# A change to a kernel

A Trainium2 kernel in Tile. Each change is traced through the code before it is run; then its result is given, and at the end why.

## The inputs

From the reference program:

~~~python
D_MODEL = 1024
BATCH = 1
SEQ = 128
DEPTH = 2
DEC_BATCH = 1
DEC_SEQ = 512
PAST_LEN = 256
GRID_W = 64
HEAD_DIM = 64
H_RWKV = 4
H_NA = 4
H_GQA = 8
H_GQA_KV = 2
GQA_GROUP = H_GQA // H_GQA_KV
W_RWKV = H_RWKV * HEAD_DIM
W_NA = H_NA * HEAD_DIM
W_GQA = H_GQA * HEAD_DIM
W_GQA_KV = H_GQA_KV * HEAD_DIM
LORA_W = 64
LORA_A = 64
LORA_G = 128
SHORT_CONV = 3
RWKV_IN = 3 * W_RWKV + 2 * LORA_W + 2 * LORA_A + LORA_G
NA_IN = 3 * W_NA
GQA_IN = W_GQA + 2 * W_GQA_KV
D_IN = RWKV_IN + NA_IN + GQA_IN
NA_ROWS = 8
NA_COLS = 16
Q_BLOCK = 128
ROPE_BASE = 10000.0
ROPE_FREQ = HEAD_DIM // 4
D_FF = ((8 * D_MODEL + 3 * 256 - 1) // (3 * 256)) * 256
DEEPNORM_ALPHA = (2 * DEPTH) ** 0.25
DEEPNORM_BETA = (8 * DEPTH) ** -0.25
LN_EPS = 1e-5
RMS_EPS = 1e-6
GN_EPS = 64e-5
NEG_INF = -1e30
kernel_name = 'hybrid_rwkv7_natten_gqa_diffusion_step'
~~~

The reference program's inputs, by name, type and shape:

~~~text
x_prompt: float32 [1, 128, 1024]
x_sample: float32 [1, 512, 1024]
state_rwkv: float32 [1, 2, 2, 4, 64, 64]
cache_na_k: float32 [1, 2, 256, 4, 64]
cache_na_v: float32 [1, 2, 256, 4, 64]
cache_gqa_k: float32 [1, 2, 256, 2, 64]
cache_gqa_v: float32 [1, 2, 256, 2, 64]
c: float32 [1, 1024]
c_ctx: float32 [1024]
w_mod: float32 [2, 1024, 6144]
b_mod: float32 [2, 6144]
w_in: float32 [2, 1024, 2688]
rwkv_conv: float32 [2, 3, 1152]
rwkv_w0: float32 [2, 2, 256]
rwkv_w2: float32 [2, 2, 64, 256]
rwkv_a0: float32 [2, 2, 256]
rwkv_a2: float32 [2, 2, 64, 256]
rwkv_g2: float32 [2, 128, 256]
rwkv_k_k: float32 [2, 256]
rwkv_k_a: float32 [2, 256]
rwkv_r_k: float32 [2, 4, 64]
rwkv_lnx_w: float32 [2, 256]
rwkv_lnx_b: float32 [2, 256]
na_rpb: float32 [2, 4, 15, 31]
gqa_q_norm: float32 [2, 64]
gqa_k_norm: float32 [2, 64]
w_out: float32 [2, 1024, 1024]
ln1_w: float32 [2, 1024]
ln1_b: float32 [2, 1024]
w_ffn_in: float32 [2, 1024, 5632]
w_ffn_out: float32 [2, 2816, 1024]
ln2_w: float32 [2, 1024]
ln2_b: float32 [2, 1024]
~~~

## The kernel

This version passes the check below. Parts that the changes do not touch are left out, as marked.

~~~python
import itertools
import math
import types
import concourse.bass as bass
import concourse.tile as tile
from concourse import mybir
F32 = mybir.dt.float32
F32R = mybir.dt.float32r
AF = mybir.ActivationFunctionType
ALU = mybir.AluOpType
AX = mybir.AxisListType
PSUM = bass.MemoryType.PSUM
DRAM = bass.MemoryType.DRAM
P = 128
L = 2
D = 1024
KT = D // P
NCTX = 128
NLAT = 512
NT = NCTX + NLAT
NCH = 320
FF = 2816
FT = FF // P
PARTS = ((0, 8), (8, 7), (15, 7))
ALPHA = (2 * L) ** 0.25
E0 = math.exp(-0.5)
CH = 64
# ... lines 28 to 30 left out
PAD, RW, RP = 16, 64, 80
MP = 4 * (16 * CH + 16)
# ... lines 33 to 47 left out
def bc(ap, axis, n):
    a = ap.unsqueeze(axis)
    shape = list(a.shape)
    shape[axis] = n
    return a.broadcast_to(shape)
class Tensor:
    def __init__(self, eng):
        self.eng, self.now = eng, 0.0
    def matmul(self, out, lhsT, rhs, **kw):
        n = math.prod(out.shape[1:])
        if lhsT.dtype == F32R:
            self.now += n / 2400
        else:
            self.now += (max(n, 100) if out.shape[0] > CH else max(n, 80) * 0.55) / 600
        self.eng.matmul(out, lhsT, rhs, **kw)
# ... lines 63 to 74 stand in the diff
        return ap.bitcast(F32)
    def consts(self):
        nc, I = self.nc, self.I
        cp = self.cp
        self.ident = cp.tile([P, P], F32, name="ident")
        nc.scalar.dma_start(self.ident, I["ident"])
# ... lines 81 to 104 left out
        for l in range(L):
            t = cp.tile([P, PPN], F32, name=f"pp{l}")
            nc.scalar.dma_start(t, I["pp"][l])
            self.pp.append(t)
# ... lines 109 to 112 left out
    def zero_scratch(self):
# ... lines 114 to 116 left out
        self.xd, self.td = [], []
        for i in range(8):
            for lst, nm in ((self.xd, "xd"), (self.td, "td")):
# ... lines 120 to 155 left out
    def mod_block(self, l, j, c, w):
        nc = self.nc
        for i in range(2):
            o = w if i else self.t([P, D], "modx", mybir.dt.bfloat16)
            nc.vector.tensor_tensor_reduce(o, w, c[:, i], 1.0, self.par(l, "b_mod", j), ALU.mult, ALU.add, self.modT[l][:, j, i:i + 1])
    def mod(self, j0, n, pool, bufs=2, width=4 * P):
        nc = self.nc
        ps = self.psum("pv")
        w0, nb = j0 * P, n // 2 * P
        for k in range(KT):
# ... lines 166 to 168 left out
            for j in range(2):
                self.te.matmul(ps[32 * j:32 * j + 32, 0:nb], self.cst[:, k].rearrange("p a b -> p (a b)"),
# ... lines 171 to 175 left out
        pt = self.psum("pv")
        for b in range(n // 2):
            self.te.transpose(pt[:, b * CH:(b + 1) * CH], sb[:, b * P:(b + 1) * P], self.ident[0:CH, 0:CH])
        src = pt[:, 0:n // 2 * CH].rearrange("p (b j w r) -> p b j w r", j=2, w=2, r=16)
        for w in range(2):
            nc.vector.tensor_tensor(
                self.modT[0][:, j0:j0 + n, w].rearrange("p (j b) -> p b j", j=2),
                src[:, :, :, w, 0],
                self.par(0, "b_mod", j0, n).rearrange("p (j b) -> p b j", j=2), ALU.add)
    def coefs(self, l, which, ln):
# ... lines 186 to 190 left out
        nc.vector.tensor_scalar(A, sc, 1.0, None, ALU.add)
        if ln is None:
            nc.vector.tensor_copy(B, sh)
            return A, B
        w, b = ln
        nc.vector.tensor_tensor(B, A, bc(b, 2, 2), ALU.mult)
        nc.vector.tensor_tensor(B, B, sh, ALU.add)
        nc.vector.tensor_tensor(A, A, bc(w, 2, 2), ALU.mult)
# ... lines 199 to 213 stand in the diff
                self.step(t)
    def drain(self, *tasks):
        for t in tasks:
            while t in self.tasks:
# ... lines 218 to 224 stand in the diff
        if scale == 1.0:
            self.nc.scalar.copy(hi, src)
            self.nc.vector.tensor_tensor(lo, src, self.r32(hi), ALU.subtract)
        else:
# ... lines 229 to 236 stand in the diff
    def head_spread(self, ps, v, blocks):
        for col, t0, a, n in blocks:
            for h in range(2):
                self.te.matmul(ps[h * CH:(h + 1) * CH, a:a + n], v[t0:t0 + n, col + h:col + h + 1].broadcast_to([n, CH]),
                               self.ident[t0:t0 + n, t0:t0 + n], start=True, stop=True, skip_group_check=True)
    def weights(self, dram, n=1024, tag="w", dst=None):
        nc = self.nc
        pool, bufs = (self.wp, 2) if tag == "w" else (self.bp, 2)
        hi, lo = dst or (pool.tile([P, n], F32R, name=tag + p, tag=tag + p, bufs=bufs) for p in ("hi", "lo"))
        raw = self.wp.tile([P, n], F32, name="wraw", tag="wraw", bufs=2)
        nc.sync.dma_start(raw, dram)
        with self.tc.high_priority(offset=50):
            self.split(raw, hi, lo)
        return hi, lo
    def mm3(self, out, wh, wl, xh, xl, first, last):
        nc = self.nc
        self.te.matmul(out, wh, xh, start=first, stop=False)
        self.te.matmul(out, wh, xl, start=False, stop=False)
        self.te.matmul(out, wl, xh, start=False, stop=last)
    def run(self):
        tc, nc, I, O = self.tc, self.nc, self.I, self.O
        from contextlib import ExitStack
        with ExitStack() as es:
            self.cp = es.enter_context(tc.tile_pool(name="cp", bufs=1))
            self.tp = es.enter_context(tc.tile_pool(name="tp", bufs=1))
            self.dp = es.enter_context(tc.tile_pool(name="dp", bufs=1, space=DRAM))
            self.pp_pool = es.enter_context(tc.tile_pool(name="ps", bufs=1, space=PSUM))
            self.lnS, self.lnQ = [None] * 2, [None] * 2
            self.tasks, self.begun, self.te = [], None, Tensor(self.nc.tensor)
            self.xres = self.dp.tile([P, KT, NT], F32, name="xres")
            self.open_act(0)
            self.open_tmp(0)
            with tc.tile_pool(name="mod0", bufs=1, reuse_waits="tile") as mp:
# ... lines 270 to 285 left out
    def first_input(self, pool):
        nc, I = self.nc, self.I
        SK = 2
        with self.tc.high_priority(offset=200):
            c = self.silu_rows(pool, True)
        ws, xs, wm, shifts = [], [], {}, []
        def load(k):
# ... lines 293 to 301 left out
            xs.append(pool.tile([P, NT], F32, name=f"x{k}"))
# ... lines 303 to 330 left out
    def layer(self, l):
        tc, nc, I, O = self.tc, self.nc, self.I, self.O
        with tc.tile_pool(name=f"big{l}", bufs=1, reuse_waits="tile") as bp:
            self.bp = bp
            self.proj_all(l)
            with tc.tile_pool(name=f"out{l}", bufs=1, reuse_waits="tile") as op:
# ... lines 337 to 339 left out
        with tc.tile_pool(name=f"ffn{l}", bufs=1, reuse_waits="tile") as bp:
# ... lines 341 to 345 left out
    def proj(self, l, mts):
        ws = [self.weights(self.I["w_in_f"][l, mt]) for mt in mts]
        pair = [self.psum("s2") for _ in mts] if len(mts) < 3 else None
        for c in range(2):
            xh, xl = self.xm[c]
            for i, (hi, lo) in enumerate(ws):
                if pair:
                    ps = pair[i][:, c * 512:c * 512 + NCH]
                else:
                    ps = self.psum("rw")[:, :NCH] if c == 0 else self.psum("s2")[:, :NCH]
                for k in range(KT):
                    s = slice(k * P, (k + 1) * P)
                    self.mm3(ps, hi[:, s], lo[:, s], xh[:, k, :], xl[:, k, :], k == 0, k == KT - 1)
# ... lines 359 to 361 left out
    def proj_all(self, l):
        tc, nc, I, O, bp = self.tc, self.nc, self.I, self.O, self.bp
# ... lines 364 to 368 left out
        if l == 0:
            mods = self.spawn(itertools.chain(*(self.mod(j, 4, self.tpool) for j in (16, 20))))
# ... lines 371 to 376 left out
        if l == 0:
            self.drain(mods)
            mods = self.spawn(itertools.chain(*(self.mod(j, 4, self.tpool) for j in (24, 28, 32, 36))))
        for slot in range(2):
            self.spawn(self.rwkv_slot(l, slot, bp)).ready += 40.0 * slot
# ... lines 382 to 385 left out
            self.drain(mods)
        self.close_act()
    def mixing(self, l, op):
        self.op = op
        with self.tc.tile_pool(name=f"at{l}", bufs=2, side="right", reuse_waits="tile") as at:
            self.at = at
# ... lines 392 to 398 stand in the diff
        s2 = self.psum("s2")
        self.acc = [s2[:, i * 512:i * 512 + NCH] for i in range(2)]
        for ks in (KORD[:6], KORD[6:]):
            for k in ks:
                for c in range(2):
                    self.split(self.out[k][0][:, c * NCH:(c + 1) * NCH], *(x[:, k, :] for x in self.xm[c]))
            for k in ks:
                for (hi, lo), ps in zip(ws, self.acc):
                    self.mm_k(ps, hi, lo, 0, k, KORD)
                    with self.tc.high_priority(offset=HQ):
                        self.tick()
            with self.tc.high_priority(offset=HQ):
                self.weave()
    def rwkv_slot(self, l, slot, pool):
        def new():
            if not self.jobs[slot]:
                return None, None
            key, stages = self.rwkv_job(l, *self.jobs[slot].pop(0), slot, pool)
            return (key, stages), self.spawn(next(stages), 1)
        cur, feats = new()
        while cur:
            (ft, hb, d), stages = cur
            while feats in self.tasks:
                yield max(feats.ready - self.te.now, 0.1)
            yield from next(stages)
            yield from next(stages)
            states, (cur, feats) = next(stages), new()
            yield from states
            half = hb if d == 0 else 1 - hb
            if not self.first("end", ft, half):
                self.spawn(self.rwkv_end(l, ft, half), 1)
    def conv(self, l, mts):
        nc = self.nc
        xs = {}
        for i, c, ps in self.proj(l, mts) if self.begun is None else self.begun:
# ... lines 434 to 452 left out
    def rwkv_begin(self, l):
        nc, I, bp, f = self.nc, self.I, self.bp, self.f
# ... lines 455 to 457 left out
        self.rw, self.out, self.pre, self.fresh, self.made = {}, {}, {}, set(), [0, 0]
        self.jobs = [[(ft, slot, d) for ft in range(2) for d in range(2)] for slot in range(2)]
        for n in ("w2", "a2", "g2"):
            self.rw[n] = bp.tile([P, 256], F32, name=n)
            nc.gpsimd.dma_start(self.rw[n], I[n][l])
        st = bp.tile([P, 2, 2, CH], F32, name="st")
# ... lines 464 to 470 left out
        self.rw.update(hb=hb, mka=mka)
        ps, self.kk = self.psum("rw"), []
        for ft in range(2):
# ... lines 474 to 483 left out
        for ft in range(2):
# ... lines 485 to 491 left out
        rk = self.tp.tile([P, P], F32, name="rk", tag="rk", bufs=1)
# ... lines 493 to 510 left out
        while self.pre[ft] in self.tasks:
            yield 1.0
        o, bonus, gate = self.out[ft][0][:, s], self.out[ft][1][:, s], f[4 + ft][:, s]
        ps = self.psum("rw")
# ... lines 515 to 519 left out
        ps = self.psum("rw")
# ... lines 521 to 525 left out
        ps = self.psum("rw")
# ... lines 527 to 532 left out
    def first(self, *key):
        new = key not in self.fresh
# ... lines 535 to 538 left out
    def rwkv_job(self, l, ft, hb, d, slot, pool):
        nc, I, O, f = self.nc, self.I, self.O, self.f
# ... lines 541 to 600 left out
        def products():
# ... lines 602 to 605 left out
            md = self.dp.tile([H5, 2, MP], F32, name="md", tag="md", bufs=4)
# ... lines 607 to 699 left out
        def states():
# ... lines 701 to 748 left out
            elif (d, hb) == (1, 1):
                seqs = (range(0, 3), "lat"), (range(3, 5), "ctx")
            else:
                seqs = (range(0, 5), "lat"),
            for seq, kind in seqs:
                if kind == "ctx":
                    nc.gpsimd.memset(ST[:, seq[0], :], 0.0)
                else:
                    while hb == 1 and (ft, d) not in self.fresh:
                        yield 1.2675
                    nc.gpsimd.tensor_copy(ST[:, seq[0], :], self.carry[ft, d])
                for c in seq:
                    end = c == seq[-1]
                    if end and kind == "lat" and hb == 1:
                        break
                    if not end:
# ... lines 765 to 767 left out
                    ps = self.psum("rw")
                    for h in range(2):
                        self.te.matmul(ps[hs[h], 0:CH], G[hs[h], c, :], ST[hs[h], c, :], start=True, stop=True, skip_group_check=True)
                    nc.vector.scalar_tensor_tensor(U[:, c, :], ST[:, c, :], W[:, c:c + 1], U[:, c, :], ALU.mult, ALU.add)
                    nc.vector.tensor_tensor(nxt, U[:, c, :], ps[:, 0:CH], ALU.add)
                    if end and kind == "ctx":
                        nc.gpsimd.dma_start(O["state"][l, d, ft], nxt)
                    elif end:
                        self.fresh.add((ft, d))
                    yield 0.78
            ps = self.psum("rw")
            for c in range(H5):
                o = slice(c * CH, (c + 1) * CH)
                for h in range(2):
                    self.te.matmul(ps[hs[h], o], ST[hs[h], c, :], RHO[hs[h], c, :], start=True, stop=True, skip_group_check=True)
            nc.vector.tensor_tensor(out, out, ps[:, :NCH], ALU.add)
            yield 0.4875
        return (ft, hb, d), iter((features(), products(), inverse(), states()))
    def bias_rows(self, l):
# ... lines 787 to 789 left out
        nc.sync.dma_start(rp[:, PAD:PAD + 31], self.I["rpb"][l])
        self.rpx = self.dp.tile([60 * 16 * (RP - 1) + 16 + RP], F32, name=f"rpx{l}")
        b = self.rpx[0:1]
        nc.sync.dma_start(bass.AP(tensor=b.tensor, offset=b.offset, ap=[[16 * (RP - 1), 60], [RP, 16], [1, RW]]), bc(rp[:, :], 1, 16))
    def load_attn(self, l):
        nc, I, at = self.nc, self.I, self.at
        self.nvc = at.tile([P, 2, 256], F32, name="nvc", bufs=1)
        nc.gpsimd.dma_start(self.nvc, I["c_na_v"][l])
        self.gvc = at.tile([P, 2, P], F32, name="gvc", bufs=1)
        nc.gpsimd.dma_start(self.gvc, I["c_g_v"][l])
        self.left, self.got, self.hurry = [4] * 6, set(), False
        self.units_ = self.units(l)
        self.loader = self.spawn(self.loads(l), 3)
    def na_values(self, l, ft):
        nc = self.nc
        vw = self.vw[ft] = self.at.tile([P, 4, 2, P], F32, name="vw", tag="vw", bufs=1)
        vr = self.vd.rearrange("(r c) f -> r c f", c=64)[:, :, ft * P:(ft + 1) * P]
        for j in range(4):
            for hf in range(2):
                nc.sync.dma_start(vw[:, j, hf, :], vr[hf * 4:hf * 4 + 4, NA_LO[j]:NA_LO[j] + NA_N, :])
            yield 0.7
    def na_bias(self, l, hd):
        if hd % 2 == 0:
            self.braw[hd // 2] = self.at.tile([P, 2, 8, 48], F32, name="braw", tag="vw", bufs=1)
        raw = self.braw[hd // 2][:, hd % 2]
        b = self.rpx[0:1]
        off = hd * 15 * 16 * (RP - 1) + PAD + 15 - 16
        self.nc.sync.dma_start(raw, bass.AP(tensor=b.tensor, offset=b.offset + off, ap=[[RP - 1, P], [16 * (RP - 1), 8], [1, 48]]))
    def na_masked(self, hd, j):
        bias = self.bias[hd, j] = self.at.tile([P, 8, NA_N], F32, name="bias", bufs=8)
        o = NA_LO[j] - 16 * j + 16
        self.nc.gpsimd.tensor_tensor(bias, self.braw[hd // 2][:, hd % 2, :, o:o + NA_N], bc(self.nmask[:, j * NA_N:(j + 1) * NA_N], 1, 8), ALU.add)
    def loads(self, l):
        self.ks, self.qs, self.vw, self.braw, self.bias = {}, {}, {}, {}, {}
        def after(*g):
            while not self.hurry and any(self.left[i] for i in g):
                yield 1.0
        def na(ft):
            for h in range(2):
                self.na_bias(l, 2 * ft + h)
                yield 1.0
            for h in range(2):
                self.qs[ft, h] = self.stacked(self.nqd[ft], h, "qs", NLAT, 4)
                yield 1.3
                yield from self.doubled(self.nkd[ft], h, (0, 2 * ft + h))
# ... lines 835 to 839 left out
        def gqa(kv, m):
            if m == 0:
                yield from self.doubled(self.gkd, kv, (1, kv))
            for u in range(2):
                self.qs[2 + 2 * kv + m, u] = self.stacked(self.gqd[2 * m + u], kv, "qs", NLAT, 4)
                yield 1.0
        for n, (g, need) in enumerate(((0, ()), (2, ()), (3, (0,)), (1, (0, 2)), (4, (3,)), (5, (1,)))):
            yield from after(*need)
            yield from na(g) if g < 2 else gqa((g - 2) // 2, g % 2)
            self.got.add(g)
    def need(self, g):
        self.hurry = True
        while g not in self.got:
            self.step(self.loader)
        self.hurry = False
    def stacked(self, dram, h, name, n, bufs):
        t = self.at.tile([P, n], F32R, name=name, tag=name, bufs=bufs)
        self.nc.sync.dma_start(self.r32(t), dram[:, h * CH:(h + 1) * CH, :])
        return t
    def doubled(self, dram, h, key):
        t = self.ks[key] = self.at.tile([P, 2, 768], F32R, name="ks", tag="ks", bufs=3)
        for u in range(2):
            self.nc.sync.dma_start(self.r32(t[u * CH:(u + 1) * CH]), dram[:, h * CH:(h + 1) * CH, :].rearrange("a p n -> p a n"))
            yield 2.0
    def out_parts(self, dram, hi, lo):
        self.nc.sync.dma_start(dram[0], self.r32(hi))
        self.nc.sync.dma_start(dram[1], self.r32(lo))
# ... lines 867 to 872 left out
    def na_qk(self, l):
# ... lines 874 to 876 left out
        self.nqd = self.dp.tile([2, 2, P, NLAT], F32, name=f"nqd{l}")
        self.nkd = self.dp.tile([2, 2, P, 768], F32, name=f"nkd{l}")
        for ft in range(2):
            hi, lo = self.t([P, NLAT], "nqh", F32R), self.t([P, NLAT], "nql", F32R)
            hv, lv = (t.rearrange("p (j r c) -> p r j c", j=4, r=8) for t in (hi, lo))
            for _, c, ps in self.proj(l, [9 + ft]):
                if c == 0:
                    nc.scalar.mul(self.nqc[:, ft, :], ps[:, 0:NCTX], 0.125)
                    ps, r = ps[:, NCTX:], slice(0, 3)
                else:
                    r = slice(3, 8)
                self.split(ps.rearrange("p (r j c) -> p r j c", j=4, c=16), hv[:, r], lv[:, r])
            self.out_parts(self.nqd[ft], hi, lo)
        for ft in range(2):
            hi, lo = self.t([P, NLAT], "nkh", F32R), self.t([P, NLAT], "nkl", F32R)
            hv, lv = (t.rearrange("p (r c) -> p r c", r=8) for t in (hi, lo))
            for _, c, ps in self.proj(l, [11 + ft]):
                if c == 0:
                    nc.scalar.copy(self.nkc[:, ft, :], ps[:, 0:NCTX])
                    ps, r = ps[:, NCTX:], slice(5, 8)
                else:
                    r = slice(0, 5)
                self.split(ps.rearrange("p (r c) -> p r c", c=64), hv[:, r][:, ::-1], lv[:, r][:, ::-1], 0.125)
            nc.gpsimd.dma_start(self.O["na_k"][l, ft], self.nkc[:, ft, :])
            self.out_parts(self.nkd[ft][:, :, 0:NLAT], hi, lo)
            self.cached(self.nkd[ft], self.I["c_na_k"][l][:, ft, :], 0.125)
    def rope(self, x, hi, dram):
        nc = self.nc
        lo = self.t([P, NLAT], "shuf", F32R)
# ... lines 906 to 912 left out
    def gqa_qk(self, l):
# ... lines 914 to 918 left out
        self.gqd = self.dp.tile([4, 2, P, NLAT], F32, name=f"gqd{l}")
        self.gkd = self.dp.tile([2, P, 768], F32, name=f"gkd{l}")
# ... lines 921 to 923 left out
        rs = self.r32(rr[:, :])
        for _, c, ps in self.proj(l, [17]):
# ... lines 926 to 928 left out
        ps = self.psum("rw")
# ... lines 930 to 933 left out
        ps = self.psum("s2")
# ... lines 935 to 939 left out
        self.cached(self.gkd, self.I["c_g_k"][l], 1.0)
        self.gqc = bp.tile([P, 4, NCTX], F32, name="gqc")
        self.grs = bp.tile([P, 5, 4, 2], F32, name="grs")
        for i in range(4):
            qr = self.t([P, NT], "qr")
            hi = self.t([P, NT], "qsq", F32R)
            sq = self.r32(hi[:, :])
            for _, c, ps in self.proj(l, [13 + i]):
                s = slice(c * NCH, (c + 1) * NCH)
                nc.scalar.mul(qr[:, s], ps, self.par(l, "q_norm"))
                nc.scalar.activation(sq[:, s], ps, AF.Square)
            ps = self.psum("rw")
# ... lines 952 to 954 left out
            self.rope(qr[:, NCTX:], hi[:, :NLAT], self.gqd[i])
        nc.vector.reciprocal(self.grs, self.grs)
        nc.vector.tensor_scalar(self.grs, self.grs, 0.125, None, ALU.mult)
    def values(self, l):
        nc, bp, O = self.nc, self.bp, self.O
        self.vc = bp.tile([P, 384], F32, name="vc")
        self.gv = bp.tile([P, 4, P], F32, name="gv")
        self.vd = self.dp.tile([NLAT, 256], F32, name=f"vd{l}")
        for q in range(3):
            vf = self.t([P, NT], "vf")
            for _, c, ps in self.proj(l, [18 + q]):
                nc.scalar.copy(vf[:, c * NCH:(c + 1) * NCH], ps)
            pt = self.psum("rw")
            for t in range(4):
                self.te.transpose(pt[:, t * P:(t + 1) * P], vf[:, NCTX + t * P:NCTX + (t + 1) * P], self.ident)
            if q < 2:
                nv = self.t([P, 4, P], "nv")
                nc.scalar.copy(nv, pt.rearrange("p (t f) -> p t f", t=4))
                for t in range(4):
                    for u in range(2):
                        row = 7 - 2 * t - u
                        nc.sync.dma_start(self.vd[row * 64:row * 64 + 64, q * P:(q + 1) * P], nv[u * 64:u * 64 + 64, t, :])
            else:
                nc.scalar.copy(self.gv, pt.rearrange("p (t f) -> p t f", t=4))
            pt = self.psum("rw")
            self.te.transpose(pt[:, 0:P], vf[:, 0:NCTX], self.ident)
            nc.scalar.copy(self.vc[:, q * P:(q + 1) * P], pt[:, 0:P])
        nc.gpsimd.dma_start(O["na_v"][l], self.vc[:, 0:256])
        nc.gpsimd.dma_start(O["g_v"][l], self.vc[:, 256:384])
    def attention(self, units):
        for unit in units:
            yield from unit
    def units(self, l):
        for kt in range(6):
            yield self.ctx_pair(l, kt)
        def unit(g, j, st):
            self.need(g)
            if g < 2:
                qk = [(self.qs[g, h], self.ks[0, 2 * g + h], self.bias[2 * g + h, j]) for h in range(2)]
                yield from self.na_pair(l, g, j, qk, self.vw[g], st)
            else:
                kv, m = divmod(g - 2, 2)
                yield from self.gqa_pair(l, kv, m, j, [self.qs[g, u] for u in range(2)], self.ks[1, kv], st)
            self.left[g] -= 1
        for g in (0, 2, 3, 1, 4, 5):
            st = {}
            for j in range(4):
                yield unit(g, j, st)
    def softmax(self, ps, n, negmax, scale, sums=None):
        nc = self.nc
        p = self.at.tile([P, 768], F32, name="prob", tag="prob", bufs=4)
        if sums is not None:
            nc.scalar.activation(p[:, :n], ps, AF.Exp, bias=negmax, scale=scale, accum_out=sums)
            return p
        sm = self.tp.tile([P, 1], F32, name="sm", tag="sm", bufs=4)
        nc.scalar.activation(p[:, :n], ps, AF.Exp, bias=negmax, scale=scale, accum_out=sm)
        rc = self.tp.tile([P, 1], F32, name="rc", tag="rc", bufs=4)
        nc.vector.reciprocal(rc, sm)
        nc.scalar.mul(p[:, :n], p[:, :n], rc)
        return p
    def normed(self, o, pv, sums, view):
        nc = self.nc
        nc.vector.reciprocal(sums, sums)
        ps = self.psum("rw")
        self.head_spread(ps, sums.rearrange("p t h -> p (t h)"), [(2 * t, 0, t * P, P) for t in range(4)])
        nc.scalar.copy(o, view(ps))
        nc.vector.tensor_tensor(o, o, view(pv), ALU.mult)
    def transposed(self, p, nb):
        nc = self.nc
        pT = self.at.tile([P, 6, P], F32, name="pT", tag="pT", bufs=4)
        for b0 in range(0, nb, 4):
            n = min(4, nb - b0)
            pt = self.psum("rw")
            for b in range(n):
                self.te.transpose(pt[:, b * P:(b + 1) * P], p[:, (b0 + b) * P:(b0 + b + 1) * P], self.ident)
# ... lines 1030 to 1032 left out
    def ctx_pair(self, l, kt):
        nc = self.nc
        hs = (slice(0, CH), slice(CH, P))
        pr, pT = [], []
        s2 = self.psum("s2")
        for h in range(2):
# ... lines 1039 to 1042 left out
            ps = s2[:, h * 512:(h + 1) * 512]
            self.te.matmul(ps[:, 0:NCTX], q, k, start=True, stop=True)
            nm = self.tp.tile([P, 1], F32, name="nm", tag="nm", bufs=4)
            nc.vector.tensor_reduce(nm, ps[:, 0:NCTX], AX.X, ALU.max, negate=True)
            sc = 1.0
            if kt >= 2:
                sc = self.grs[:, 0, kt - 2, h:h + 1]
                nc.vector.tensor_tensor(nm, nm, sc, ALU.mult)
            pr.append(self.softmax(ps[:, 0:NCTX], NCTX, nm, sc))
            yield 2.7275 if h else 0.0
        for h in range(2):
            pT.append(self.transposed(pr[h], 1))
            yield 0.8728 if h else 0.0
        pv = self.psum("pv")
        for h in range(2):
            if kt < 2:
                o, vcol = pv[hs[h], 0:P], kt * P + h * CH
            else:
                o, vcol = pv[hs[kt % 2], h * P:(h + 1) * P], 256 + h * CH
            self.te.matmul(o, self.vc[:, vcol:vcol + CH], pT[h][:, 0, :], start=True, stop=True, skip_group_check=True)
        if kt < 2:
            nc.scalar.copy(self.out[2 + kt][0][:, 0:NCTX], pv[:, 0:P])
        else:
            for h in range(2):
                nc.scalar.copy(self.out[3 + 2 * h + kt // 2][0][hs[kt % 2], 0:NCTX], pv[hs[kt % 2], h * P:(h + 1) * P])
    def na_pair(self, l, ft, j, qk, vw, st):
        nc = self.nc
        hs = (slice(0, CH), slice(CH, P))
        nw = 8 * NA_N
        pr, pT = [], []
        s2 = self.psum("s2")
        for h in range(2):
            q, k, bias = qk[h]
            ps = s2[:, h * 512:(h + 1) * 512]
            for a in range(2):
                kw = k[:, a, 0:NLAT].rearrange("p (r c) -> p r c", c=64)[:, :, NA_LO[j]:NA_LO[j] + NA_N]
                self.te.matmul(ps[:, 0:nw].rearrange("p (r c) -> p r c", c=NA_N), q[:, j * P:(j + 1) * P], kw, start=(a == 0), stop=(a == 1))
            for a in range(2):
                self.te.matmul(ps[:, nw:512], q[:, j * P:(j + 1) * P], k[:, a, NLAT:], start=(a == 0), stop=(a == 1))
            mc = self.tp.tile([P, 1], F32, name="mc", tag="mc", bufs=4)
            nc.vector.tensor_reduce(mc, ps[:, nw:512], AX.X, ALU.max)
            mx = self.tp.tile([P, 1], F32, name="mx", tag="mx", bufs=4)
            nc.vector.tensor_tensor_reduce(ps[:, 0:nw], ps[:, 0:nw], bias.rearrange("p r n -> p (r n)"), 1.0, mc, ALU.add, ALU.max, mx)
            nm = self.tp.tile([P, 1], F32, name="nm", tag="nm", bufs=4)
            nc.vector.tensor_scalar(nm, mx, -1.0, None, ALU.mult)
            if j == h == 0:
                st["sm"] = self.tp.tile([P, 4, 2], F32, name="sms", tag="sms", bufs=2)
            pr.append(self.softmax(ps[:, 0:512], 512, nm, 1.0, st["sm"][:, j, h:h + 1]))
            yield 3.2729999999999997 if h else 0.0
        for h in range(2):
            pT.append(self.transposed(pr[h], 4))
            yield 1.091 if h else 0.0
        if j == 0:
            st["pv"] = self.psum("pv")
        pv = st["pv"]
        for b in range(4):
            for h in range(2):
                v = vw[:, j, b, h * CH:(h + 1) * CH] if b < 2 else self.nvc[:, b - 2, ft * P + h * CH:ft * P + (h + 1) * CH]
                self.te.matmul(pv[hs[h], j * P:(j + 1) * P], v, pT[h][:, b, :], start=(b == 0), stop=(b == 3), skip_group_check=True)
        if j == 3:
            o = self.out[2 + ft][0][:, NCTX:]
            yield 1.0
            view = lambda t: t.rearrange("p (j r c) -> p j r c", j=4, r=8)
            self.normed(o.rearrange("p (r j c) -> p j r c", r=8, j=4), pv, st["sm"], view)
    def gqa_pair(self, l, kv, m, t, qs, ks, st):
        nc = self.nc
        hs = (slice(0, CH), slice(CH, P))
        pr, pT = [], []
        for h in range(2):
            q = qs[h][:, t * P:(t + 1) * P]
            ps = self.psum("s2")
            for c in (slice(0, 512), slice(512, 768)):
                for a in range(2):
                    self.te.matmul(ps[:, c], q, ks[:, a, c], start=(a == 0), stop=(a == 1))
            nm = self.tp.tile([P, 1], F32, name="nm", tag="nm", bufs=4)
            sc = self.grs[:, 1 + t, 2 * m + h, kv:kv + 1]
            nc.vector.tensor_reduce(nm, ps[:, 0:768], AX.X, ALU.max, negate=True)
            nc.vector.tensor_tensor(nm, nm, sc, ALU.mult)
            if t == h == 0:
                st["sm"] = self.tp.tile([P, 4, 2], F32, name="sms", tag="sms", bufs=2)
            pr.append(self.softmax(ps[:, 0:768], 768, nm, sc, st["sm"][:, t, h:h + 1]))
            yield 3.8185 if h else 0.0
        for h in range(2):
            pT.append(self.transposed(pr[h], 6))
            yield 1.3092 if h else 0.0
        if t == 0:
            st["pv"] = self.psum("pv")
        pv = st["pv"]
        vs = slice(kv * CH, (kv + 1) * CH)
        for b in range(6):
            v = self.gv[:, b, vs] if b < 4 else self.gvc[:, b - 4, vs]
            for h in range(2):
                self.te.matmul(pv[hs[h], t * P:(t + 1) * P], v, pT[h][:, b, :], start=(b == 0), stop=(b == 5), skip_group_check=True)
        if t == 3:
            yield 1.0
            self.normed(self.out[4 + 2 * kv + m][0][:, NCTX:], pv, st["sm"], lambda t: t)
    def gated(self, l, which, mt, c, ps, xa, z):
        nc = self.nc
        for w, (a, b) in enumerate(GRP):
            a, b = max(a, c * NCH), min(b, (c + 1) * NCH)
            if a < b:
                g = self.modT[l][:, (16 if which == 0 else 40) + mt, w:w + 1]
                q = slice(a - c * NCH, b - c * NCH)
                nc.vector.scalar_tensor_tensor(z[:, a:b], ps[:, q], g, xa[:, q], ALU.mult, ALU.add)
    def sums(self, c, first, z):
        nc = self.nc
        if first:
# ... lines 1150 to 1153 left out
        else:
            sq = self.t([P, NCH], "lnsq")
            nc.scalar.activation(sq, z, AF.Square)
            nc.vector.tensor_tensor(self.lnQ[c], self.lnQ[c], sq, ALU.add)
            nc.vector.tensor_tensor(self.lnS[c], self.lnS[c], z, ALU.add)
    def norm(self, c, z, AB, xm, res, dst, lnS, lnQ, eps=0):
        nc = self.nc
        s = slice(c * NCH, (c + 1) * NCH)
        mean = self.bp.tile([P, NCH], F32, name="lnm", tag=f"lnm{c}")
        rstd = self.bp.tile([P, NCH], F32, name="lnr", tag=f"lnr{c}")
        ps = self.psum("s2")
        m = self.tp.tile([P, 9], F32, name="lnv", tag="lnv", bufs=1)
        for j, x in enumerate((lnS, lnQ)):
            for i, a in enumerate(T3):
                self.te.matmul(ps[:, 3 * j + i:3 * j + i + 1], x[:, a:a + P], self.onesd[:, 0:1], start=True, stop=True)
# ... lines 1169 to 1173 left out
        ps = self.psum("s2")
        for j, dst_ in enumerate((mean, rstd)):
            for i, t0, a, n in B3:
                self.te.transpose(ps[:, 512 * j + a:512 * j + a + n], m[t0:t0 + n, 3 * j + i // 2:3 * j + i // 2 + 1].broadcast_to([n, P]),
# ... lines 1178 to 1180 left out
        def affine(kt):
            zk = z[:, kt, s]
            if dst is None:
                nc.scalar.activation(zk, zk, AF.Identity, bias=res[:, 1, kt:kt + 1], scale=res[:, 0, kt:kt + 1])
            else:
                y = self.t([P, NCH], "y")
                nc.scalar.activation(y, zk, AF.Identity, bias=res[:, 1, kt:kt + 1], scale=res[:, 0, kt:kt + 1])
                (nc.sync if xm is None else nc.gpsimd).dma_start(dst[:, kt, s], y)
# ... lines 1189 to 1214 left out
    def new_x(self, slot):
        pool = self.ap_ if slot < 2 else self.bp
        return tuple(pool.tile([P, KT, NCH], F32R, name=f"x{n}{slot}", tag=f"x{n}{slot}") for n in "hl")
# ... lines 1218 to 1222 left out
    def tail(self, l):
        nc, I, O, bp = self.nc, self.I, self.O, self.bp
# ... lines 1225 to 1227 left out
        last = l == L - 1
# ... lines 1229 to 1234 left out
        def end(mt, c, ps):
# ... lines 1236 to 1258 left out
        for _ in range(KT + 1):
# ... lines 1260 to 1263 left out
        for part, (q0, nq) in enumerate(PARTS):
            end = part == len(PARTS) - 1
# ... lines 1266 to 1290 left out
            if end:
                self.drain(*self.tasks)
                if not last:
                    AB = self.coefs(l + 1, 0, (self.par(l, "ln2_w", 0, 8), self.par(l, "ln2_b", 0, 8)))
            for cs in ((0,), (1,)) if end else ((0, 1),):
                if end and not last:
                    xm[cs[0]] = self.new_x(1 - cs[0])
                for mt in range(KT):
                    ps = {c: self.psum("rw")[:, :NCH] for c in cs}
                    hi, lo = self.weights(I["w_ffn_out"][l, mt, :, q0 * P:(q0 + nq) * P], nq * P, "wf"[mt % 2])
# ... lines 1301 to 1322 left out
        for i, (hi, lo) in enumerate(ws):
# ... lines 1324 to 1330 left out
    def mm_k(self, ps, hi, lo, c, k, ks=range(KT)):
# ... lines 1332 to 1342 left out
OUTS = {
# ... lines 1344 to 1424 left out
def un_lay(np, r):
    y = r["y"].transpose(2, 1, 0).reshape(NT, D)
    st = r["state"].reshape(L, 2, 2, 2, CH, CH).transpose(0, 1, 2, 3, 5, 4).reshape(1, L, 2, 4, CH, CH)
# ... lines 1428 to 1433 left out
def kernel(**inputs):
# ... lines 1435 to 1439 left out
    I = {k[3:]: nc.dram_tensor(k, v.shape, mybir.dt.from_np(v.dtype), kind="ExternalInput").ap() for k, v in arrays.items()}
    O = {k: nc.dram_tensor("out_" + k, s, F32, kind="ExternalOutput").ap() for k, s in OUTS.items()}
# ... lines 1442 to 1445 left out
~~~

## The check

Each version is built for the chip and then run in the instruction-level simulator with its race detector on. The run must end, and the outputs must be finite and agree with the reference within bounds. A version can fail by a data race, a semaphore race, a deadlock, NaN or inf, wrong values, a read of memory that it has not written, or a refusal by the build. The simulator fills memory that was never written with NaN and refuses most reads of bytes that still belong to an earlier tile. Tile gives a tile its slot at its first write; tiles of one tag take their slots in the order in which the code first writes them, while other ready work may be reordered; a deadlock over slots is found when the kernel is built.

## Change 1, to the kernel above

~~~diff
--- before.py
+++ after.py
@@ -63,12 +63,118 @@
     def transpose(self, out, src, ident):
         self.now += math.prod(out.shape[1:]) / 1400
         self.eng.transpose(out, src, ident)
+class Names:
+    def __init__(self, *dicts):
+        self.names = {d[k][tuple([slice(0, 1)] * len(d[k].shape))].tensor.name for d in dicts for k in d}
+        self.scratch = ("nqd", "nkd", "gqd", "gkd", "vd", "rpx", "md", "td", "xd", "xres")
+    def __contains__(self, name):
+        return name in self.names or name.rstrip("0123456789_") in self.scratch
+class Model:
+    def __init__(self, nc):
+        self.nc, self.n, self.block, self.pe, self.mode = nc, 0, None, 0.0, None
+        self.free, self.gaps, self.used, self.before = {}, {}, {}, {}
+    def region(self, arg):
+        a = getattr(arg, "bass_ap", None)
+        if a is None:
+            return None
+        dims = [list(d) for d in a.ap]
+        name, n = a.tensor.name, 1
+        for _, c in dims[1:]:
+            n *= c
+        if name in self.nc_dram:
+            lo = a.offset + sum(min(0, s * (c - 1)) for s, c in dims)
+            hi = a.offset + sum(max(0, s * (c - 1)) for s, c in dims) + 1
+            return name, 0, 1, lo, hi, n, dims[0][1]
+        pitch = max(dims[0][0], 1)
+        p, f = divmod(a.offset, pitch)
+        lo = f + sum(min(0, s * (c - 1)) for s, c in dims[1:])
+        hi = f + sum(max(0, s * (c - 1)) for s, c in dims[1:]) + 1
+        return name, p, p + dims[0][1], lo, hi, n, dims[0][1]
+    def last(self, r, writes):
+        name, p0, p1, f0, f1 = r[:5]
+        if name not in self.used:
+            self.used[name] = []
+            old = self.used.get(self.before.get(name), ())
+            return max((u[5] for u in old), default=0.0) if not writes else 0.0
+        return max((u[5] for u in self.used[name] if (u[0] or not writes) and u[1] < p1 and p0 < u[2] and u[3] < f1 and f0 < u[4]), default=0.0)
+    def place(self, e, t, d):
+        g = self.gaps.setdefault(e, [])
+        i = len(g)
+        while i and g[i - 1][0] > t:
+            i -= 1
+        if i and g[i - 1][1] > t:
+            t = g[i - 1][1]
+        while i < len(g) and g[i][0] < t + d:
+            t = max(t, g[i][1])
+            i += 1
+        g.insert(i, (t, t + d))
+        del g[:-60]
+        return t + d
+    def add(self, ins):
+        e, op = ins.engine, ins.opcode
+        outs = [r for r in map(self.region, ins.outs) if r]
+        inp = [r for r in map(self.region, ins.ins) if r]
+        if not outs:
+            return None
+        t = max([self.last(r, True) for r in inp] + [self.last(r, False) for r in outs]) + 0.07
+        n = max(r[5] for r in outs + inp)
+        E = mybir.EngineType
+        pe = False
+        if op == "Matmult":
+            pe = True
+            k, m = inp[1][6], inp[1][5]
+            n = inp[0][5]
+            mode = (128 if k > CH else CH, 128 if m > CH else CH)
+            if ins.ins[0].bass_ap.dtype == F32R:
+                d = max(n * 0.458e-3, 0.06)
+            elif ins.is_transpose:
+                d = max(n, m) / 1200
+            else:
+                d = 2 * max(n * 0.883e-3, m / 1200)
+            d *= (mode[0] / 128) * (mode[1] / 128) * (1.25 if mode != (128, 128) else 1.0)
+            if mode != self.mode:
+                d += 0.1
+                self.mode = mode
+            self.pe = max(self.pe, t) + d
+            end = self.pe + 0.15
+        elif op == "DMACopy":
+            issue = {E.SP: 0.5, E.Pool: 0.65, E.Activation: 0.3}.get(e, 0.4)
+            t = self.place(e, t, issue)
+            q = (e, "q")
+            end = self.free[q] = max(self.free.get(q, 0.0), t + 1.3) + n * max(outs[0][6], inp[0][6] if inp else 1) * 4 / 200e3
+            end += 0.7
+        else:
+            d = {E.DVE: (0.15, 1.04e-3), E.Activation: (0.14, 0.87e-3), E.Pool: (0.2, 2.4e-3)}.get(e, (0.1, 0.0))
+            end = self.place(e, t, d[0] + n * d[1])
+        for w, rs in ((True, outs), (False, inp)):
+            for r in rs:
+                u = self.used.setdefault(r[0], [])
+                u.append((w,) + r[1:5] + (end,))
+                del u[:-48]
+        return pe, op == "DMACopy" and outs[0][0] in self.nc_dram, end
+    def read(self):
+        bb = self.nc.cur_bb.bb
+        if bb is not self.block:
+            self.block, self.n = bb, 0
+        new, self.n = bb.instructions[self.n:], len(bb.instructions)
+        got = [g for g in map(self.add, new) if g]
+        return any(g[0] for g in got), max((g[2] for g in got if not g[1]), default=0.0)
 class Task:
     def __init__(self, gen, rank=0):
-        self.gen, self.rank, self.ready = gen, rank, 0.0
+        self.gen, self.rank, self.ready, self.due = gen, rank, 0.0, 0.0
+    def at(self):
+        g = self.gen
+        while getattr(g, "gi_yieldfrom", None) is not None and hasattr(g.gi_yieldfrom, "gi_frame"):
+            g = g.gi_yieldfrom
+        f = getattr(g, "gi_frame", None)
+        return (f.f_code.co_name, f.f_lineno) if f else None
 class Build:
     def __init__(self, tc, I, O):
         self.tc, self.nc, self.I, self.O = tc, tc.nc, I, O
+        self.banks = {"s2": (2, 1024), "rw": (3, 512), "pv": (1, 512)}
+        self.ring, self.tags, self.known = {k: [] for k in self.banks}, [], {}
+        self.model = Model(self.nc)
+        self.model.nc_dram = Names(I, O)
     def t(self, shape, name, dt=F32):
         return self.tpool.tile(shape, dt, name=name, tag="t", bufs=self.tbufs)
     def r32(self, ap):
@@ -199,15 +305,43 @@
         return A, B
     def spawn(self, gen, rank=0):
         t = Task(gen, rank)
-        t.ready = self.te.now
+        t.ready, t.due = self.te.now, self.model.pe
         self.tasks.append(t)
         return t
     def step(self, t):
+        m = self.model
+        m.read()
+        at, self.tags, mode = t.at(), [], m.mode
+        m.mode = None
         lat = next(t.gen, self)
+        first = self.first_mode()
+        m.mode = mode
+        pe, end = m.read()
+        self.known[at] = (pe, first, tuple(self.tags))
         if lat is self:
             self.tasks.remove(t)
         else:
             t.ready = self.te.now + (lat or 0.0)
+            t.due = max(m.pe if pe else t.due, end if (lat or 0.0) > 0.35 and t.rank < 3 else 0.0)
+            if t.rank == 3 or not pe and not end:
+                t.due = max(t.due, m.pe) + (lat or 0.0)
+    def first_mode(self):
+        m = self.model
+        for i in self.nc.cur_bb.bb.instructions[m.n:]:
+            if i.opcode == "Matmult":
+                r = m.region(i.ins[1])
+                return 128 if r[6] > CH else CH, 128 if r[5] > CH else CH
+    def start(self, t):
+        m = self.model
+        pe, mode, tags = self.known.get(t.at(), (True, None, ()))
+        if not pe:
+            return t.due, t.due
+        s = max(t.due, m.pe)
+        for tag in tags:
+            old = self.ring[tag][-self.banks[tag][0]:]
+            if len(old) == self.banks[tag][0]:
+                s = max(s, max((u[5] for u in m.used.get(old[0], ())), default=0.0))
+        return s + (0.1 if mode and mode != m.mode else 0.0), t.due
     def tick(self):
         for t in list(self.tasks):
             if t.ready <= self.te.now:
@@ -218,7 +352,7 @@
                 self.step(t)
     def weave(self, *tasks):
         while any(t in self.tasks for t in tasks or self.tasks):
-            t = min(self.tasks, key=lambda t: (max(t.ready - self.te.now, 0.0), t.ready))
+            t = min(self.tasks, key=self.start)
             self.te.now = max(self.te.now, t.ready)
             self.step(t)
     def split(self, src, hi, lo, scale=1.0):
@@ -229,8 +363,14 @@
             self.nc.scalar.mul(hi, src, scale)
             self.nc.vector.scalar_tensor_tensor(lo, src, scale, self.r32(hi), ALU.mult, ALU.subtract)
     def psum(self, tag):
-        bufs, n = {"s2": (2, 1024), "rw": (3, 512), "pv": (1, 512)}[tag]
-        return self.pp_pool.tile([P, n], F32, name="ps_" + tag, tag="ps_" + tag, bufs=bufs)
+        bufs, n = self.banks[tag]
+        t = self.pp_pool.tile([P, n], F32, name="ps_" + tag, tag="ps_" + tag, bufs=bufs)
+        ring, name = self.ring[tag], t[:, 0:1].tensor.name
+        if len(ring) >= bufs:
+            self.model.before[name] = ring[-bufs]
+        ring.append(name)
+        self.tags.append(tag)
+        return t
     def head_sums(self, ps, col, x, ones, starts):
         for i, a in enumerate(starts):
             self.te.matmul(ps[:, col + 2 * i:col + 2 * i + 2], x[:, a:a + P], ones[:, 0:P:CH], start=True, stop=True)
@@ -392,7 +532,8 @@
             self.load_attn(l)
             for k in range(2, KT):
                 self.out[k] = op.tile([P, NT], F32, name=f"o{k}"),
-            self.weave(*(self.spawn(self.attention(self.units_), 2) for _ in range(2)))
+            with self.tc.manual_schedule(engines={mybir.EngineType.PE}):
+                self.weave(*(self.spawn(self.attention(self.units_), 2) for _ in range(2)))
     def mixed(self, l):
         self.wo = ws = [self.weights(self.I["w_out"][l, mt]) for mt in range(2)]
         self.xm = [self.new_x(c) for c in range(2)]
~~~

### Trace

1. Hunks in order.
 - `Names`, `Model`: build-time estimator. It reads emitted instructions and emits none.
 - `Task`: adds `due` and `at()`.
 - `Build.__init__`: adds `banks` (s2: 2 slots of 1024; rw: 3 of 512; pv: 1 of 512), `ring`, `tags`, `known`, `model`.
 - `spawn`/`step`: set `due` from modelled times; `first_mode`, `start` are new.
 - `weave`: next task is now `min(self.tasks, key=self.start)`.
 - `psum`: same tags, sizes and bufs, plus bookkeeping.
 - `mixing`: the attention weave runs inside `manual_schedule(engines={mybir.EngineType.PE})`.

2. Do new names exist before use? `self.banks` and `self.model` are set in `__init__`, and `self.te` in `run` before any `spawn`. `self.ring[tag]` is created for all three tags. `at()` on an `itertools.chain` finds no `gi_yieldfrom` and no `gi_frame`, so it returns None, a legal key. A finished generator also gives None. Whether `bass_ap`, `cur_bb.bb.instructions` and `manual_schedule` have the shape used is the builder's matter, and no printed line contradicts it.

3. PSUM space: s2 is 2 × 4 KiB, rw 3 × 2 KiB, pv 1 × 2 KiB, so 8 + 6 + 2 = 16 KiB. That is the whole 16 KiB the Trainium skill gives per partition, and it is unchanged.

4. Nested stepping: `need` calls `self.step(self.loader)` inside a step. The inner call reassigns `self.tags` and restores its own `mode`. It only degrades the estimate recorded for the outer step, with no effect on memory.

5. Waiting tasks: `while hb == 1 and (ft, d) not in self.fresh: yield 1.2675` emits nothing. `step` then gives `t.due = max(t.due, m.pe) + lat`, so such a task moves behind ready ones. No livelock in weave is visible.

6. What does manual order on PE change? Previously a matmul waiting for a PSUM slot could be passed by other ready PE work. Inside the new block, PE work keeps emission order. So if a matmul needs a slot whose release depends on a PE instruction emitted later, PE stands still for ever. The question is which PSUM tiles stay open across a yield while another task can allocate the same tag.

7. Tile s2 in `na_pair`: one tile serves both heads, across `yield 3.27... if h else 0.0`. With 2 slots, A (na) holds X after head 0, and B (gqa) takes Y then Z, one per head. If B's head 1 came before A's head 1, Z would wait on X. A's `due` is set at its head 0, earlier than B's head 0, so A normally goes first; a stale `rw` estimate on A's yield line could invert this. Possible, not shown.

8. Tile pv has one slot. It opens at `if j == 0: st["pv"] = self.psum("pv")` and is last read at j == 3 in `normed`. The two streams share `self.units_`: after the six `ctx_pair` units, A takes (0,0), B (0,1), A (0,2), B (0,3), A (2,0), and so on. Units alternate while the streams keep pace, so one stream is at (g,3) while the other is at (g',0).

9. Does unit order protect `st["pv"]` for j = 1? The j = 0 task started first, and both PV steps share a key, so the estimates differ only by `due`. The earlier one goes first in the usual case. A KeyError is not shown.

10. Last trip of a group, with A at (g,3) and B at (g',0). A emits its PV matmuls, then `yield 1.0`, and only on the next step calls `self.normed(...)`. That emits `head_spread`, PE matmuls into an rw tile, then `nc.scalar.copy(o, view(ps))`, then `nc.vector.tensor_tensor(o, o, view(pv), ALU.mult)`. This last read releases pv, and it depends on the `head_spread` matmuls.

11. If B's PV step falls between A's PV and A's `normed`, B's first matmul writes a new pv tile, needing the only slot. The slot waits on A's vector multiply, that multiply on `head_spread`, and `head_spread` stands behind B's matmul in PE's fixed order. The cycle is closed: the build finds a deadlock.

12. Does `weave` prevent that? `start` adds a slot wait only for tags in `self.known[t.at()]`. B's PV step starts at `yield 1.3092 if h else 0.0`. The same line is the start of the head-1 transpose step, so the key is shared. B's own transpose step just wrote `known[key]` with tags ("rw", "rw"). Thus `start` does not look at pv for B, unless the other stream overwrote that entry meanwhile.

13. And A? After the PV step `pe` is true and lat 1.0 > 0.35, so `t.due = max(m.pe, end)`, where `end` for a matmul is `self.pe + 0.15`. A's `normed` is due 0.15 after its last PV matmul. B, its transposes done and copies finished by then, has `due` at or below `m.pe`, so `s_B = m.pe` (barring an rw wait) against `s_A = m.pe + 0.15`. The key takes B. If other steps push `m.pe` past both, the tie falls to the smaller `due`, which is again B's.

14. How likely is that timing? Both streams start together. B lags by about one unit of exponentials: na 2 × (0.14 + 512 × 0.87e-3) ≈ 1.2 us, gqa ≈ 1.6 us. A's PV lasts 8 × 0.14 ≈ 1.1 us for na, and 12 × 0.14 ≈ 1.7 us for gqa, in the model. B's transposes can fill PE while A's copies finish. With RWKV tasks also queued, PE runs behind, and service becomes first-come by `due`: A T0, B T0, A T1, B T1, A PV, B PV, A `normed`. There are five group changes (0→2→3→1→4→5) in each of two layers, ten chances. If B's transposes instead come after A's PV, its `due` is later than A's and A wins, so a pass remains possible.

15. Before the first group: could `ctx_pair` unit 5 allocate pv after (0,0) opened it? Its steps are shorter and started earlier, so no.

16. Data order: semaphores and PSUM bank ordering remain generated by Tile, and no operand changes. Races, NaN and wrong values likely have no source here, though the emission order does change.

17. Weighing: the one fault with a full chain is pv. It has a single slot, PE order is fixed, the release lies behind `yield 1.0`, and the scheduler key overlooks pv. It depends on modelled timing but has ten occasions, and it would be met at build time. The s2 inversion is a weaker path to the same end. The forecast is a deadlock over slots found by the build.

Verdict before the run: it deadlocks (chance of passing: 36 in 100).

### Result

The version deadlocked.

~~~text
DeadlockException: Deadlock detected!
Tile rk_14367 (needed by I-14368, InstTensorScalarPtr from kernel.py::634) is waiting for a slot of tag 'rk' (without tag= or offset=, a tile's tag is its name) of pool 'tp' (bufs=1); all of that tag's slots are held by rk_5956.
Tile FT1_5839 (needed by I-5885, InstTensorCopy from kernel.py::722) is waiting for a slot of tag 'FT1' (without tag= or offset=, a tile's tag is its name) of pool 'big0' (bufs=1); all of that tag's slots are held by FT1_4120.
Tile RHO0_5850 (needed by I-5851, InstTensorCopy from kernel.py::771) is waiting for a slot of tag 'RHO0' (without tag= or offset=, a tile's tag is its name) of pool 'big0' (bufs=1); all of that tag's slots are held by RHO0_4255.
Tile ps_pv_5339 (needed by I-5340, InstMatmult from kernel.py::62) is waiting for a slot of tag 'ps_pv' (without tag= or offset=, a tile's tag is its name) of pool 'ps' (bufs=1); all of that tag's slots are held by ps_pv_5042.
If the tiles on a line above must be live at the same time, raise bufs= for their tag or give some of them another tag.
  line 1583, in kernel: with tile.TileContext(nc) as tc:
~~~

## Trying a fix

Steps 8 to 13 found it: `ps_pv_5339`, needed by matmul I-5340, waits for the one `ps_pv` slot that `ps_pv_5042` holds. The rk, FT1 and RHO0 lines likely follow from it. The repair below emits `normed` before any stream opens another pv tile, whatever the modelled times.

~~~diff
--- before.py
+++ after.py
@@ -940,4 +940,5 @@
         nc.gpsimd.dma_start(self.gvc, I["c_g_v"][l])
         self.left, self.got, self.hurry = [4] * 6, set(), False
+        self.pv_open = False
         self.units_ = self.units(l)
         self.loader = self.spawn(self.loads(l), 3)
@@ -1123,4 +1124,10 @@
         nc.gpsimd.dma_start(O["na_v"][l], self.vc[:, 0:256])
         nc.gpsimd.dma_start(O["g_v"][l], self.vc[:, 256:384])
+    def take_pv(self, j, st):
+        while self.pv_open if j == 0 else "pv" not in st:
+            yield 0.5
+        if j == 0:
+            self.pv_open = True
+            st["pv"], st["n"] = self.psum("pv"), 0
     def attention(self, units):
         for unit in units:
@@ -1161,4 +1168,5 @@
         nc.scalar.copy(o, view(ps))
         nc.vector.tensor_tensor(o, o, view(pv), ALU.mult)
+        self.pv_open = False
     def transposed(self, p, nb):
         nc = self.nc
@@ -1191,8 +1199,11 @@
                 nc.vector.tensor_tensor(nm, nm, sc, ALU.mult)
             pr.append(self.softmax(ps[:, 0:NCTX], NCTX, nm, sc))
-            yield 2.7275 if h else 0.0
+            if h:
+                yield 2.7275
         for h in range(2):
             pT.append(self.transposed(pr[h], 1))
             yield 0.8728 if h else 0.0
+        while self.pv_open:
+            yield 0.5
         pv = self.psum("pv")
         for h in range(2):
@@ -1230,10 +1241,10 @@
                 st["sm"] = self.tp.tile([P, 4, 2], F32, name="sms", tag="sms", bufs=2)
             pr.append(self.softmax(ps[:, 0:512], 512, nm, 1.0, st["sm"][:, j, h:h + 1]))
-            yield 3.2729999999999997 if h else 0.0
+            if h:
+                yield 3.2729999999999997
         for h in range(2):
             pT.append(self.transposed(pr[h], 4))
             yield 1.091 if h else 0.0
-        if j == 0:
-            st["pv"] = self.psum("pv")
+        yield from self.take_pv(j, st)
         pv = st["pv"]
         for b in range(4):
@@ -1241,7 +1252,10 @@
                 v = vw[:, j, b, h * CH:(h + 1) * CH] if b < 2 else self.nvc[:, b - 2, ft * P + h * CH:ft * P + (h + 1) * CH]
                 self.te.matmul(pv[hs[h], j * P:(j + 1) * P], v, pT[h][:, b, :], start=(b == 0), stop=(b == 3), skip_group_check=True)
+        st["n"] += 1
         if j == 3:
             o = self.out[2 + ft][0][:, NCTX:]
             yield 1.0
+            while st["n"] < 4:
+                yield 0.5
             view = lambda t: t.rearrange("p (j r c) -> p j r c", j=4, r=8)
             self.normed(o.rearrange("p (r j c) -> p j r c", r=8, j=4), pv, st["sm"], view)
@@ -1267,6 +1281,5 @@
             pT.append(self.transposed(pr[h], 6))
             yield 1.3092 if h else 0.0
-        if t == 0:
-            st["pv"] = self.psum("pv")
+        yield from self.take_pv(t, st)
         pv = st["pv"]
         vs = slice(kv * CH, (kv + 1) * CH)
@@ -1275,6 +1288,9 @@
             for h in range(2):
                 self.te.matmul(pv[hs[h], t * P:(t + 1) * P], v, pT[h][:, b, :], start=(b == 0), stop=(b == 5), skip_group_check=True)
+        st["n"] += 1
         if t == 3:
             yield 1.0
+            while st["n"] < 4:
+                yield 0.5
             self.normed(self.out[4 + 2 * kv + m][0][:, NCTX:], pv, st["sm"], lambda t: t)
     def gated(self, l, which, mt, c, ps, xa, z):
~~~

`pv_open` keeps a new pv tile from being opened until `normed` is emitted, and `n` makes `normed` follow all four units. Waiting steps raise `due`, so the other stream advances. The s2 tile of `na_pair` and `ctx_pair` no longer spans a yield. A waiter keeps two of the four pT slots, leaving two. Space is unchanged. The main risk is a PSUM or SBUF tile held across a yield in left-out RWKV lines, which fixed PE order could still block. Chance of passing: 72 in 100.

The patched version passed the check.

The patch cures the fault for the check: the build ends and the simulated outputs are within bounds, though the patched version was not run on a chip. It keeps manual PE order and the modelled task choice. It gives up interleaving between the two heads' scores in `na_pair` and `ctx_pair`, which this fault did not need. No run tested those hunks, the count `n` or the `ctx_pair` guard alone.

## Why change 1 failed

The rule that decides is in the code: pv has one slot, PE order is fixed, and the last read of pv depends on the `head_spread` matmuls. Those must therefore be emitted before another tile's first PV matmul. The message does not name the two units; a group change is likely, a late `ctx_pair` the other possibility. Before the change PE was not pinned, so Tile could let `head_spread` pass the waiting matmul.

On a chip. The build stops while the instructions are being ordered, so no program exists and nothing reaches a chip.

The trace in hindsight. The forecast was right. Steps 10 to 12 and the first comparison of step 13 decide it.

Step 12's `("rw", "rw")` holds for a GQA unit, where six blocks take two rw tiles. At the change 3→1, B is an NA unit whose four blocks take one, so the list there is `("rw",)`. The conclusion stands.

Step 13 leaves out the 0.1 that `start` adds when the recorded mode differs from `m.mode`. Where A and B are units of different kinds, B's entry is its transposes, mode (128, 128), while A's PV leaves (128, 64). So `s_B` is `m.pe + 0.1`, still below A's `m.pe + 0.15`. Where both are GQA units, A's PV step has overwritten the entry, with no tags, and `s_B = m.pe` holds. The tie that step 13 adds need not occur, since the 0.1 can fall on one task alone.

Step 14's service order is a guess. Step 15's "so no" rests on one too; the patched version guards `ctx_pair` as well, and the message does not decide between them. The result settles that a pv inversion occurs.

Step 7's Z need not wait on X: once the tiles of its tag that the code first writes before it have taken their slots, a tile here waits for a slot only while all slots of its tag are held, and Y's slot is free once B's head-0 maximum and exponential have read it. The patched version takes the yield between the heads out of `na_pair` all the same, and its pass does not show that this was needed. Step 9's doubt about `st["pv"]` is guarded there by `"pv" not in st`.

To carry over. When a change pins PE to emission order, check each tag, in PSUM or SBUF, whose tiles stay open across a `yield`. While all slots of the tag are held, no PE instruction that needs a further slot, directly or through its inputs, may be emitted before the PE work that leads to the release of one of them.
